# A change to a kernel

A Trainium2 kernel in raw Bass. Each change is traced through the code before it is run; then its result is given, and at the end why.

## The inputs

From the reference program:

~~~python
D_MODEL = 1024
BATCH = 1
SEQ = 256
DEPTH = 2
SSD_EXPAND = 2
SSD_INNER = SSD_EXPAND * D_MODEL
SSD_HEAD_DIM = 64
SSD_HEADS = SSD_INNER // SSD_HEAD_DIM
SSD_GROUPS = 4
SSD_STATE = 128
SSD_CONV = 5
SSD_CHUNK = 128
SSD_CONV_CH = SSD_INNER + 2 * SSD_GROUPS * SSD_STATE
DIFF_HEAD_DIM = 64
DIFF_HEADS = D_MODEL // (2 * DIFF_HEAD_DIM)
DIFF_WIDTH = DIFF_HEADS * 2 * DIFF_HEAD_DIM
Q_BLOCK = 128
ROPE_THETA = 10000.0
MEM_TOKENS = 256
CROSS_HEADS = 4
CROSS_HEAD_DIM = D_MODEL // CROSS_HEADS
CROSS_WIDTH = CROSS_HEADS * CROSS_HEAD_DIM
N_BRANCH = 3
IN_COLS = (SSD_INNER + SSD_CONV_CH + 2 * SSD_HEADS + 4 * DIFF_WIDTH
           + 2 * CROSS_WIDTH + N_BRANCH * D_MODEL)
DEEPNORM_ALPHA = (2 * DEPTH) ** 0.25
DEEPNORM_BETA = (8 * DEPTH) ** -0.25
NORM_EPS = 1e-5
N_META = 16
CONV_GROUPS = 8
CONV_GROUP_DIM = 64
D_CONV = CONV_GROUPS * CONV_GROUP_DIM
CONV_WIDTH = 3
MLA_HEADS = 8
QK_NOPE = 64
QK_ROPE = 32
V_HEAD = 64
Q_LORA = 256
KV_LORA = 128
NEG_INF = -1e30
def setup_inputs(seed=0):
    out = dict(first_inputs(seed))
    for name, value in second_inputs(seed + 1).items():
        if name != "x":
            out[name + "_2"] = value
    return out
def setup_inputs(seed=0):
    import zlib
    import numpy as np
    out = dict(_drawn_inputs(seed))
    spreads = {}
    factors = {'mem': 6.403,
     'conv_b': 8.0,
     'd_skip': 8.0,
     'ssd_norm_w': 8.0,
     'diff_lam': 8.0,
     'diff_norm_w': 8.0,
     'w_mem_kv': 6.037,
     'w_br_cross': 6.103,
     'gate_b': 8.0,
     'ln_g': 3.697,
     'ln_b': 3.611,
     'mix_b_gate_2': 8.0,
     'q_norm_g_2': 8.0,
     'kv_norm_g_2': 8.0}
    for name, (base, spread) in spreads.items():
        noise = np.random.default_rng([zlib.crc32(name.encode()), seed]).standard_normal(out[name].shape)
        drawn = base * np.exp(spread * noise) if base else spread * noise
        out[name] = __import__('jax').numpy.asarray(drawn.astype(out[name].dtype))
    for name, factor in factors.items():
        out[name] = (out[name] * factor).astype(out[name].dtype)
    return out
~~~

## The kernel

This version passes the check below. Parts that the changes do not touch are left out, as marked.

~~~python
import math
from contextlib import ExitStack
import concourse.bass as bass
from concourse import mybir
import numpy as np
F32 = mybir.dt.float32
F32R = mybir.dt.float32r
I32 = mybir.dt.int32
ACT = mybir.ActivationFunctionType
ALU = mybir.AluOpType
AXX = mybir.AxisListType.X
ds = bass.ds
P = 128
D = 1024
KT = D // P
DEPTH = 2
SEQ = 256
META = 16
TOK2 = META + SEQ
TOK_TILES = [(0, 128), (128, 128), (256, 16)]
SSD_INNER, SSD_HEADS, GROUPS, HEADS_PER_GROUP = 2048, 32, 4, 8
Z0, X0 = 0, SSD_INNER
# ... lines 23 to 30 left out
CONV_TAPS, CONV_TILES = 5, 24
DIFF_DIM, CROSS_DIM = 64, 256
ALPHA = (2 * DEPTH) ** 0.25
SUB = 4
NORM_EPS, RMS_EPS = 1e-5, 1e-6
ROPE_THETA = 10000.0
LAMBDA_INIT = [0.8 - 0.6 * math.exp(-0.3 * n) for n in range(DEPTH)]
D_FF = 2816
FT = D_FF // P
CONV2 = 512
MLA_HEADS, NOPE, ROPE, VH = 8, 64, 32, 64
QD = NOPE + ROPE
CQ2, CKV2, G2 = 3 * CONV2, 3 * CONV2 + 256, 3 * CONV2 + 256 + 128 + 32
MLA_SCALE = QD ** -0.5
NEG_INF = -1e30
PB_CONVB, PB_NORM, PB_GATE, PB_LNG, PB_LNB, PB_DNW = 0, 24, 40, 64, 72, 80
PB_ROWS = 81
PA_ROWS = CONV_TAPS * CONV_TILES
PC_LNG, PC_LNB, PC_GATE, PC_CONV, PC_QN, PC_KVN = 0, 24, 48, 64, 76, 78
PC_ROWS = 79
K_ID = 0
K_MU = K_ID + P
K_ML = K_MU + 2 * P
K_ONES = K_ML + 2 * P
K_MEAN = K_ONES + P
K_ROT = K_MEAN + P
# ... lines 57 to 59 left out
K_CAUS = K_SIN2 + TOK2
K_CAUS2 = K_CAUS + 3 * P
K_INV = K_CAUS2 + TOK2
K_EPS = K_INV + 1
K_SUB = K_EPS + 2
K_COLS = K_SUB + P
PARAM_LOADS = 1 + DEPTH * 18
RAW = 2
PARTS = 4
UNIT_INC = 32
LO_CREDIT = 3
SETUP_H = 15
L1_Q, L1_H = 42, 80
A_Q, B_Q, C_Q, D_Q = 0, 16, 32, 40
A_H, B_H, C_H, D_H = 0, 32, 64, 76
BASE2_Q, BASE2_H = DEPTH * L1_Q, SETUP_H + DEPTH * L1_H
L2_Q, L2_H = 46, 92
DN_Q = 11
M1_Q, M3_Q, M4_Q, M5_Q, F2_Q = 17, 21, 25, 27, 29
M1_H, M3_H, M4_H, M5_H, F2_H = 26, 34, 54, 62, 66
SCRATCH = 10368
DOWN_KT = (8, 8, 6)
TWO_PI = 2 * math.pi
# ... lines 83 to 85 left out
MAGIC = 12582912.0
PI_DOWN = 3.1415925
# ... lines 88 to 97 left out
    def rot(first, width, n):
        m = np.zeros((n, n), np.float32)
        h = width // 2
        for s in range(first, n, width):
            for i in range(h):
                m[s + h + i, s + i] = -1.0
                m[s + i, s + h + i] = 1.0
        return m
# ... lines 106 to 111 left out
        at = NOPE + h * (ROPE // 2)
# ... lines 113 to 121 left out
def build(nc, a):
    ctx = ExitStack()
    with ctx:
        def sb(name, shape, dt=F32):
            return ctx.enter_context(nc.sbuf_tensor(name, shape, dt))
        def sem(name):
            return ctx.enter_context(nc.semaphore(name))
        def overlaid(name, shape):
            at = -(-nc.sbuf_base // 32) * 32
            return sb(name, shape), nc.alloc_sbuf_tensor_at(name + "_r", shape, F32R, offset=at)
# ... lines 132 to 134 left out
        const = sb("const", [P, K_COLS])
# ... lines 136 to 143 left out
        cum_rows = nc.alloc_sbuf_tensor_at("cum_rows", [P, 2 * SEQ], F32R, offset=big_at + 4 * 7168)
# ... lines 145 to 159 left out
        head_sel = sb("head_sel", [P, SSD_HEADS], F32R)
        norm_bias = sb("norm_bias", [P, KT])
        stats = sb("stats", [P, 64])
        ps = [ctx.enter_context(nc.psum_tensor(f"ps{i}", [P, 512], F32)) for i in range(8)]
        def view(buf, at, n, w):
            return buf[:, at:at + n * w].rearrange("p (n w) -> p n w", w=w)
# ... lines 166 to 184 left out
            def __init__(self, at=0):
                self.at = at
            def __call__(self, n, w):
                v = view(scratch, self.at, n, w)
                self.at += n * w
                assert self.at <= SCRATCH
                return v
# ... lines 192 to 231 left out
        b_in, c_in, cu = cut(4, TOK2), cut(4, TOK2), cut(4, TOK2 + 4)
        lat_raw, lat, lat_rs = cut(3, TOK2), cut(3, TOK2), cut(3, TOK2)
        kr_raw, kr_t, k_head = cut(1, TOK2)[:, 0, :], cut(2, TOK2), cut(2, TOK2)
        q_raw, q_head, q_t = cut(2, TOK2), cut(2, TOK2), kr_t
        v2_tok = cut(3, 2 * VH)
        s_m, s_m2 = cut(2, 3 * P), cut(2, TOK2)
        p_h, p_h2, pT = view(scratch, 0, 2, 3 * P), view(scratch, 4 * TOK2, 2, TOK2), view(scratch, 8 * TOK2, 2, 432)
        out_tok = view(big, 0, 2, D)
        inputs_in = sem("inputs_in")
        mem_in = sem("mem_in")
        tabs_in = sem("tabs_in")
        wr = [sem(f"weights_in{i}") for i in range(RAW)]
        hi_ready = sem("weights_hi_ready")
        lo_ready = sem("weights_lo_ready")
        gd = sem("tile_done")
        gf = [sem(f"bank_free{i}") for i in range(2)]
        out_done = sem("out_done")
        params_in = sem("params_in")
        names = ("x_hi_ready mem_hi_ready rope_ready x_ready dt_done dt_pre dt_exp a_ready row_done row_hi row_ready cum_ready sel_ready first_tap conv_acc "
                 "conv_tanh conv_ready xs_turned xdt_ready cb_done bc_done expo_ready decay_ready w_ready y_done "
                 "y_gated y_squared sq_added ssq_done ssd_var ssd_rs ssd_ready "
                 "rot_done qk_ready s_done s_max p_ready mix_ready mix_turned mixT_ready pv_done o_squared osum_done "
                 "o_var o_rsq att_ready dg_tanh cg_tanh cs_done cs_max cp_ready cn_ready "
                 "cturned cT_ready cpv_done cross_ready "
                 "y_hi_ready y_split merged_sum merged_hi merged_ready mean_done centred sq_ready off_done off_squared var_done var_ready rstd_ready ln_scaled bias_ready x_full "
                 "ff_tanh h_hi_ready h_ready down_part mla_weights conv2_made mla_hi lat_squared lsum_done lvar_ready lrs_ready lat_ready "
                 "krot_done kr_ready qrot_done q_ready s2_done s2_masked s2_max "
                 "lam_dot lam_exp nega_exp angles_ready p2_ready p2_norm p2_turned p2T_ready pv2_done mla_ready out_ready")
        S = {n: sem(n) for n in names.split()}
        block = ctx.enter_context(nc.Block())
        def rows(w):
            return w.rearrange("l (k p) c -> l p k c", p=P)
        W = {n: rows(a[n]) for n in ("w_in", "w_mem_kv", "w_br_ssd", "w_br_diff", "w_br_cross", "w_out",
                                     "ffn1_w_up_2", "ffn1_w_down_2", "ffn2_w_up_2", "ffn2_w_down_2", "mix_w_in_2", "w_uq_2",
                                     "w_ukv_2", "w_br_conv_2", "w_br_mla_2", "w_o_2")}
        def wcols(name, l, k0, nk, c, n):
            return W[name][ds(l, 1), :, k0:k0 + nk, ds(c, n)].rearrange("l p k c -> p (l k) c")
        @block.sync
        def _(sp):
            sp.dma_start(const[:, :], a["constants"]).then_inc(tabs_in, 16)
            sp.dma_start(x_tok, a["x"][0].rearrange("(t p) d -> p t d", p=P)).then_inc(inputs_in, 16)
            sp.dma_start(meta_tok[0:META, 0, :], a["meta_tokens_2"]).then_inc(inputs_in, 16)
            sp.dma_start(mem_tok, a["mem"][0].rearrange("(t p) d -> p t d", p=P)).then_inc(mem_in, 16)
            def load(dst, src):
                sp.dma_start(dst, src).then_inc(params_in, 16)
            def spread(src, n):
                return src.unsqueeze(0).to_broadcast([P, n])
            load(pos_i, spread(a["positions"][0], SEQ))
            for l in range(DEPTH):
# ... lines 281 to 298 left out
            def unit(Q, u, l, *pieces):
                moves = [(raw[:, u % RAW, k0:k0 + nk, c0:c0 + n], wcols(name, l, wk, nk, c, n)) for k0, nk, c0, n, name, wk, c in pieces]
                sp.wait_ge(lo_ready, 4 * Q + 2 * u + (LO_CREDIT - 2))
                for dst, src in moves:
                    sp.dma_start(dst, src).then_inc(wr[u % RAW], 16)
            def cols(Q, u, l, name, c, wk=0, nk=KT):
                h = nk // 2
                unit(Q, u, l, (h, nk - h, 0, 2 * P, name, wk + h, c), (0, h, 0, 2 * P, name, wk, c))
            def halves(Q, u, l, name, c, c2):
                unit(Q, u, l, (0, KT, 0, P, name, 0, c), (0, KT, P, P, name, 0, c2))
            with sp.Fori(0, DEPTH) as l:
                L = l * L1_Q
                with sp.Fori(0, GROUPS) as g:
                    Q = L + g * 4 + A_Q
# ... lines 313 to 319 left out
                with sp.Fori(0, 4) as i:
                    Q = L + i * 4 + B_Q
# ... lines 322 to 324 left out
                with sp.Fori(0, 4) as i:
                    Q = L + i * 2 + C_Q
# ... lines 327 to 332 left out
            def feed_forward(l, Q, up, down):
                with sp.Fori(0, FT // 2) as i:
                    for u in range(2):
                        cols(Q + i, u, l, up, u * D_FF + i * 256)
                with sp.Fori(0, 2) as i:
                    for u in range(6):
                        cols(Q + i * 3 + DN_Q, u, l, down, (u // 3) * 256 + i * 512, (u % 3) * 8, DOWN_KT[u % 3])
            with sp.Fori(0, DEPTH) as l:
                L = l * L2_Q + BASE2_Q
# ... lines 342 to 346 left out
                with sp.Fori(0, 4) as i:
                    Q = L + i + M3_Q
# ... lines 349 to 360 left out
            for slot in range(RAW):
                sp.wait_ge(lo_ready, 4 * (BASE2_Q + DEPTH * L2_Q) + 2 * slot + 1)
                sp.sem_inc(wr[slot], UNIT_INC)
            for t in range(2):
                for b in range(2):
                    sp.wait_ge(gf[b], BASE2_H + DEPTH * L2_H + t + 2)
                sp.dma_start(a["out"][0, t * P:(t + 1) * P, :], out_tok[:, t, :]).then_inc(out_done, 16)
            sp.wait_ge(out_done, 32)
        @block.gpsimd
        def _(pool):
            def add_bias(NL, n):
                pool.wait_ge(S["bias_ready"], NL + 1)
                for o in range(KT):
                    pool.wait_ge(S["x_ready"], NL * KT + KT + o + 1)
                    x = xT[:, o, TOK2 - n:TOK2]
                    m = pool.tensor_tensor(x, x, norm_bias[:, o:o + 1].to_broadcast([P, n]), ALU.add)
                m.then_inc(S["x_full"], 1)
            with pool.Fori(0, DEPTH) as l:
                pool.memset(y_sum, 0.0)
                with pool.Fori(0, 4 * GROUPS // 2) as p:
                    for t in range(2):
                        pool.drain()
                        pool.wait_ge(S["y_squared"], l * 16 + p * 2 + t + 1)
                        pool.tensor_tensor(y_sum, y_sum, y_sq[:, t, :], ALU.add).then_inc(S["sq_added"], 1)
                add_bias(l, SEQ)
            with pool.Fori(0, 3 * DEPTH) as n:
                add_bias(n + DEPTH, TOK2)
        @block.tensor
        def _(pe):
            mm = pe.matmul
            def bank(T, k):
                pe.wait_ge(gf[k % 2], T + k // 2 + 1)
            def tile(T, k, out, pairs):
                bank(T, k)
                n = len(pairs)
                for j, (w, x) in enumerate(pairs):
                    m = mm(out, w, x, start=(j == 0), stop=(j == n - 1))
                return m.then_inc(gd, 1)
            def read(T, k):
                pe.wait_ge(gf[k % 2], T + k // 2 + 2)
            def split(Q, p):
                pe.wait_ge(lo_ready, 4 * Q + p + 1 + LO_CREDIT)
            def passes(out, s, j, x, xj, first, last):
                wh, wl, xh, xl = w_hi[:, s, j, :], w_lo[:, s, j, :], x[0][:, xj, :], x[1][:, xj, :]
                mm(out, wh, xh, start=first, stop=False)
                mm(out, wh, xl, start=False, stop=False)
                return mm(out, wl, xh, start=False, stop=last)
            def proj(Q, T, k, p, x, n=SEQ, j0=0, nk=KT):
                bank(T, k)
                split(Q, p)
                for j in range(j0, j0 + nk):
                    m = passes(ps[k % 2][:, 0:n], p % PARTS, j, x, j, j == j0, j == j0 + nk - 1)
                return m.then_inc(gd, 1)
# ... lines 414 to 417 left out
            def mean_part(T, o, n):
                read(T, o)
                m = mm(ps[2][:, 0:n], const[:, K_SUB:K_SUB + P], xT[:, o, TOK2 - n:TOK2], start=(o == 0), stop=(o == SUB - 1))
                if o == SUB - 1:
                    m.then_inc(S["mean_done"], 1)
            def square_part(NL, o, n):
                pe.wait_ge(S["sq_ready"], NL * 6 + (o // 2 + 1 if o < SUB else o - 1))
                m = mm(ps[3][:, 0:n], const[:, K_MEAN:K_MEAN + P], squares[:, o, 0:n], start=(o == 0), stop=(o == KT - 1))
                if o == KT - 1:
                    m.then_inc(S["var_done"], 1)
            def off_part(T, o, n):
                read(T, o)
                m = mm(ps[4][:, 0:n], const[:, K_MEAN:K_MEAN + P], xT[:, o, TOK2 - n:TOK2], start=(o == SUB), stop=(o == KT - 1))
                if o == KT - 1:
                    m.then_inc(S["off_done"], 1)
# ... lines 433 to 435 left out
            def turn(srcs):
                nonlocal k
                pe.wait_ge(gf[k % 2], k // 2 + 1)
                at = 0
                for s in srcs:
                    r, c = s.shape
                    m = pe.transpose(ps[k % 2][0:c, at:at + r], s, const[0:r, K_ID:K_ID + r])
                    at += r
                m.then_inc(gd, 1)
                k += 1
# ... lines 446 to 458 left out
            with pe.Fori(0, DEPTH) as l:
                L, LH = l * L1_Q, l * L1_H + SETUP_H
                def dt_tiles():
                    pe.wait_ge(S["x_full"], l + 1)
                    for t in range(2):
                        for j in range(KT):
                            m = mm(ps[2 + t][:, 0:64], xT[:, j, META + t * P:META + (t + 1) * P],
                                   w_dt[:, ds(l, 1), j, :].rearrange("p a c -> p (a c)"), start=(j == 0), stop=(j == KT - 1))
                        m.then_inc(S["dt_done"], 1)
                def cumulate():
                    pe.wait_ge(S["a_ready"], l + 1)
                    for d, t, parts in ((0, 0, ((tri_le, 0),)), (0, 1, ((ones, 0), (tri_le, 1))),
                                        (1, 1, ((tri_ge, 1),)), (1, 0, ((ones, 1), (tri_ge, 0)))):
                        c = slice(d * SSD_HEADS, (d + 1) * SSD_HEADS)
                        for j, (w, src) in enumerate(parts):
                            mm(ps[4][:, t * 64 + d * SSD_HEADS:t * 64 + (d + 1) * SSD_HEADS], w, a_tok[:, src, c],
                               start=(j == 0), stop=(j == len(parts) - 1))
                    fwd, bwd = slice(0, SSD_HEADS), slice(SSD_HEADS, 2 * SSD_HEADS)
                    rows_out = ps[7][0:SSD_HEADS, :]
                    mm(rows_out[:, 0:SEQ], a_tok[:, 0, fwd], mu, start=True, stop=False)
                    mm(rows_out[:, P:SEQ], a_tok[:, 1, fwd], tri_le, start=False, stop=True)
                    mm(rows_out[:, SEQ:2 * SEQ], a_tok[:, 1, bwd], ml, start=True, stop=False)
                    mm(rows_out[:, SEQ:SEQ + P], a_tok[:, 0, bwd], tri_ge, start=False, stop=True).then_inc(S["row_done"], 1)
                for g in range(GROUPS):
                    Q, T, G = L + g * 4 + A_Q, LH + g * 8 + A_H, l * GROUPS + g
                    if g == 0:
                        pe.wait_ge(S["x_ready"], l * KT + KT)
                    for k in range(9):
                        proj(Q, T, k, k, x1)
                        if g == 0 and k == 1:
                            dt_tiles()
                    if g == 0:
                        cumulate()
                    if g == 0:
                        pe.wait_ge(S["cum_ready"], l + 1)
                        pe.wait_ge(S["row_ready"], l + 1)
                    pe.wait_ge(S["conv_ready"], G * 6 + 4)
                    for t in range(2):
                        for j in range(4):
                            m = pe.transpose(ps[4 + 3 * t][:, j * P:(j + 1) * P], xbc[:, j, t * P:(t + 1) * P], ident)
                        m.then_inc(S["xs_turned"], 1)
                    pe.wait_ge(S["conv_ready"], G * 6 + 6)
                    for t in range(2):
                        m = mm(ps[6][:, t * SEQ:(t + 1) * SEQ], xbc[:, 4, t * P:(t + 1) * P], xbc[:, 5, :], start=True, stop=True)
                    m.then_inc(S["cb_done"], 1)
                    def spread_rows(j):
                        if j >= 2:
                            pe.wait_ge(S["expo_ready"], G * 8 + j - 1)
                        h = g * HEADS_PER_GROUP + j
                        sel = head_sel[0:64, h:h + 1].to_broadcast([64, P])
                        mm(ps[2 + j % 2][:, :], sel, cum_rows[0:64, :], start=True, stop=True).then_inc(S["bc_done"], 1)
                    def head_pair(p):
                        if p >= 2:
                            pe.wait_ge(S["y_gated"], G * 4 + p - 1)
                        if p == 0:
                            pe.wait_ge(S["xdt_ready"], G + 1)
                        pe.wait_ge(S["w_ready"], G * 8 + 2 * p + 2)
                        b = ps[4 + 2 * (p % 2)]
                        for n, (d, t, w, q) in enumerate(((0, 0, slice(0, 256), slice(0, SEQ)), (0, 1, slice(256, 384), slice(P, SEQ)),
                                                          (1, 0, slice(384, 512), slice(0, P)), (1, 1, slice(512, 768), slice(0, SEQ)))):
                            for e in range(2):
                                j = 2 * p + e
                                m = mm(b[e * 64:(e + 1) * 64, q], x_dt[:, 2 * d + t, j * 64:(j + 1) * 64], decay[:, j % 4, w],
                                       start=(n == 0), stop=(n == 3), skip_group_check=True)
                                if n == 3:
                                    m.then_inc(S["y_done"], 1)
                    spread_rows(0)
                    spread_rows(1)
                    for j in range(HEADS_PER_GROUP):
# ... lines 528 to 533 left out
                def square_sum():
                    pe.wait_ge(S["sq_added"], l * 16 + 16)
                    mm(ps[5][:, 0:SEQ], ones, y_sum, start=True, stop=True).then_inc(S["ssq_done"], 1)
                for i in range(4):
                    Q, T, N = L + i * 4 + B_Q, LH + i * 8 + B_H, l * 4 + i
                    def token_tile(k, p, t, x):
                        bank(T, k)
                        split(Q, p + 1)
                        out = ps[k % 2][:, 0:SEQ].rearrange("p (a c) -> p a c", a=2)
                        s = p % PARTS
                        for j in range(KT):
                            xh, xl = [v[:, j, t * P:(t + 1) * P] for v in x]
                            wh, wl = w_hi[:, s:s + 2, j, :], w_lo[:, s:s + 2, j, :]
                            mm(out, xh, wh, start=(j == 0), stop=False)
                            mm(out, xh, wl, start=False, stop=False)
                            m = mm(out, xl, wh, start=False, stop=(j == KT - 1))
                        m.then_inc(gd, 1)
# ... lines 551 to 619 left out
                with pe.Fori(0, 4) as i:
                    Q, T = L + i * 2 + C_Q, LH + i * 3 + C_H
# ... lines 622 to 664 left out
            def first_pair(Q, T, x, ready):
                for o in range(2):
                    bank(T, o)
                    split(Q, o)
                for j in range(KT):
                    pe.wait_ge(S["x_ready"], ready + j + 1)
                    m = [passes(ps[o][:, 0:TOK2], o, j, x, j, j == 0, j == KT - 1) for o in range(2)]
                for o in range(2):
                    m[o].then_inc(gd, 1)
# ... lines 674 to 707 left out
            with pe.Fori(0, DEPTH) as l:
                L, LH, NL = l * L2_Q + BASE2_Q, l * L2_H + BASE2_H, l * 3 + DEPTH
                feed_forward(l * 2, L, LH, NL)
                Q, T = L + M1_Q, LH + M1_H
# ... lines 712 to 723 left out
                with pe.Fori(0, 4) as i:
                    pe.wait_ge(S["lat_ready"], l + 1)
                    pe.wait_ge(S["kr_ready"], l + 1)
                    Q, T, N = L + i + M3_Q, LH + i * 5 + M3_H, l * 4 + i
# ... lines 728 to 776 left out
                with pe.Fori(0, 2) as i:
                    pe.wait_ge(S["mla_ready"], l * 4 + 5)
                    Q, T = L + i + M4_Q, LH + i * 4 + M4_H
# ... lines 780 to 785 left out
            T = BASE2_H + DEPTH * L2_H
# ... lines 787 to 793 left out
        def _(act):
            def fn(out, in_, f, **kw):
                return act.activation(out, in_, f, **kw)
            def copy(out, in_, scale=1.0):
                return act.activation(out, in_, ACT.Copy, scale=scale)
            def done(T, k):
                act.wait_ge(gd, T * 2 + k + 1)
            def split(Q, p):
                if p % 2 == 0:
                    act.wait_ge(wr[p // 2 % RAW], (Q + p // PARTS + 1) * UNIT_INC)
                copy(w_hi[:, p % PARTS, :, :], raw[:, p // 2 % RAW, :, (p % 2) * P:(p % 2 + 1) * P]).then_inc(hi_ready, 1)
            def split_after(Q, T, k, p):
                done(T, k)
                split(Q, p)
            def first_squares(NL, b_col, params, n):
                copy(norm_bias[:, :], params[:, ds(b_col, KT)]).then_inc(S["bias_ready"], 1)
                c = slice(TOK2 - n, TOK2)
                for h in range(2):
                    act.wait_ge(S["centred"], NL * 2 + h + 1)
                    t = slice(2 * h, 2 * h + 2)
                    fn(squares[:, t, 0:n], xT[:, t, c], ACT.Square).then_inc(S["sq_ready"], 1)
            def square(T, o, n):
                act.wait_ge(gf[o % 2], T + o // 2 + 2)
                fn(squares[:, o, 0:n], xT[:, o, TOK2 - n:TOK2], ACT.Square).then_inc(S["sq_ready"], 1)
            def layer_norm(T, NL, eps, n):
                c = slice(TOK2 - n, TOK2)
                for o in (6, 7):
                    square(T, o, n)
                act.wait_ge(S["off_done"], NL + 1)
                fn(off2[:, 0:n], ps[4][:, 0:n], ACT.Square).then_inc(S["off_squared"], 1)
                act.wait_ge(S["var_ready"], NL + 1)
                fn(rstd_in[:, 0:n], rstd[:, 0:n], ACT.Sqrt, bias=const[:, K_EPS + eps:K_EPS + eps + 1]).then_inc(S["rstd_ready"], 1)
                for o in range(KT):
                    act.wait_ge(S["ln_scaled"], NL * KT + o + 1)
                    fn(x_hi[:, o, c], xT[:, o, c], ACT.Identity, bias=norm_bias[:, o:o + 1]).then_inc(S["x_hi_ready"], 1)
            taps, pb_, pc_ = [t[:, :, :].rearrange("p l n -> p (l n)") for t in (pa_all, pb_all, pc_all)]
            k = 0
            for c, n in ((META, SEQ), (0, META)):
                for f in range(KT):
                    done(0, k)
                    copy(xT[:, f, c:c + n], ps[k % 2][:, 0:n]).then_inc(gf[k % 2], 1)
                    k += 1
            for b in range(2):
                act.wait_ge(gf[b], k // 2 + 1)
            for f in range(KT):
                done(0, k)
                copy(mem_hi[:, f, :], ps[k % 2][:, 0:SEQ]).then_inc(S["mem_hi_ready"], 1)
                k += 1
            for h in range(2):
                copy(x_hi[:, 4 * h:4 * h + 4, :], xT[:, 4 * h:4 * h + 4, :]).then_inc(S["x_hi_ready"], 4)
            act.wait_ge(params_in, 16 * PARAM_LOADS)
            fn(neg_a[:, :, :], neg_a[:, :, :], ACT.Exp).then_inc(S["nega_exp"], 1)
            for r in (0, SSD_HEADS):
                m = copy(head_sel[r:r + SSD_HEADS, :], const[r:r + SSD_HEADS, K_ID + r:K_ID + r + SSD_HEADS])
            m.then_inc(S["sel_ready"], 1)
            act.wait_ge(S["lam_dot"], 1)
            fn(stats[:, 4:8], stats[:, 0:4], ACT.Exp).then_inc(S["lam_exp"], 1)
            for dst, pieces in ((pa_all, ((0, PA_ROWS, 0.5),)),
                                (pb_all, ((PB_CONVB, PB_NORM, 0.5), (PB_NORM, PB_GATE, 1.0), (PB_GATE, PB_LNG, 0.5), (PB_LNG, PB_ROWS, 1.0))),
                                (pc_all, ((0, PC_GATE, 1.0), (PC_GATE, PC_CONV, 0.5), (PC_CONV, PC_ROWS, 1.0)))):
                for l in range(DEPTH):
                    done(0, k)
                    for lo, hi, s in pieces:
                        m = copy(dst[:, l, lo:hi], ps[k % 2][:, lo:hi], s)
                    m.then_inc(gf[k % 2], 1)
                    k += 1
            act.wait_ge(S["angles_ready"], 1)
            fn(sinT[:, :], red[:, 0, :], ACT.Sin)
            fn(cosT[:, :], red[:, 1, :], ACT.Sin).then_inc(S["rope_ready"], 1)
            for p in range(PARTS):
                split(0, p)
            with act.Fori(0, DEPTH) as l:
                L, LH = l * L1_Q, l * L1_H + SETUP_H
                for g in range(GROUPS):
                    Q, T, G = L + g * 4 + A_Q, LH + g * 8 + A_H, l * GROUPS + g
                    def conv_tanh(j):
                        act.wait_ge(S["conv_acc"], G * 6 + j + 1)
                        if j >= 2:
                            act.wait_ge(S["conv_ready"], G * 6 + j - 1)
                        fn(xbc_t[:, j % 2, :], xbc[:, j, :], ACT.Tanh).then_inc(S["conv_tanh"], 1)
# ... lines 874 to 876 left out
                    for j in range(6):
                        done(T, j)
                        copy(conv_in[:, j, 2:2 + SEQ], ps[j % 2][:, 0:SEQ]).then_inc(gf[j % 2], 1)
                        act.drain()
                        first = g * 4 + j if j < 4 else g + 16 + 4 * (j - 4)
                        fn(xbc[:, j, :], conv_in[:, j, 0:SEQ], ACT.Identity, scale=taps[:, ds(l * PA_ROWS + first, 1)],
                           bias=pb_[:, ds(l * PB_ROWS + first + PB_CONVB, 1)]).then_inc(S["first_tap"], 1)
                        split(Q, j + 4)
                        if j:
                            conv_tanh(j - 1)
                        if g == 0 and j == 2:
                            act.wait_ge(S["dt_pre"], l + 1)
                            fn(dt_x[:, 2, :], dt_x[:, 1, :], ACT.Exp).then_inc(S["dt_exp"], 1)
                    def z_tile(j):
                        done(T, 6 + j)
                        copy(z_silu[:, j, :], ps[j % 2][:, 0:SEQ])
                        if j >= 2:
                            act.wait_ge(S["conv_ready"], G * 6 + j + 3)
                        fn((z_t if j < 2 else xbc_t)[:, j % 2, :], ps[j % 2][:, 0:SEQ], ACT.Tanh, scale=0.5).then_inc(gf[j % 2], 1)
                        split(Q, 6 + j + 4)
# ... lines 897 to 900 left out
                    if g == 0:
                        act.wait_ge(S["row_done"], l + 1)
                        copy(cum_rows[0:SSD_HEADS, :], ps[7][0:SSD_HEADS, :]).then_inc(S["row_hi"], 1)
                        copy(cum_tok[:, :, :].rearrange("p t h -> p (t h)"), ps[4][:, 0:2 * 64]).then_inc(S["cum_ready"], 1)
                        act.drain()
                    cuts = ((0, 0, slice(0, 256), slice(0, 256)), (0, 1, slice(256, 384), slice(128, 256)),
                            (1, 0, slice(384, 512), slice(256, 384)), (1, 1, slice(512, 768), slice(256, 512)))
                    def decays(j):
                        act.wait_ge(S["bc_done"], G * 8 + j + 1)
                        for d, t, to, of in cuts:
                            at = d * SSD_HEADS + g * HEADS_PER_GROUP + j
                            m = fn(expo[:, j % 2, to], ps[2 + j % 2][:, of], ACT.Relu, scale=-1.0, bias=cum_tok[:, t, at:at + 1])
                        m.then_inc(S["expo_ready"], 1)
                        act.drain()
                        if j >= 4:
                            act.wait_ge(S["y_done"], G * 8 + j - 3)
                        fn(decay[:, j % 4, :], expo[:, j % 2, :], ACT.Exp, scale=-1.0).then_inc(S["decay_ready"], 1)
                    def gate(j):
                        done(T, 10 + j)
                        fn(gate1[:, ds(g * 6 + j, 1), :].rearrange("p a s -> p (a s)"), ps[j % 2][:, 0:SEQ], ACT.Tanh, scale=0.5,
                           bias=pb_[:, ds(l * PB_ROWS + g * 6 + (PB_GATE + j), 1)]).then_inc(gf[j % 2], 1)
                        split(Q, 10 + j + 4)
                    def square_y(p):
                        act.wait_ge(S["y_gated"], G * 4 + p + 1)
                        if g or p >= 2:
                            act.wait_ge(S["sq_added"], G * 4 + p - 1)
                        fn(y_sq[:, p % 2, :], y_ssd[:, g * 4 + p, :], ACT.Square).then_inc(S["y_squared"], 1)
# ... lines 928 to 941 left out
                with act.Fori(0, 4) as i:
                    Q, T, N = L + i * 4 + B_Q, LH + i * 8 + B_H, l * 4 + i
                    def evac(k, out, scale=1.0):
                        done(T, k)
                        copy(out, ps[k % 2][:, 0:SEQ], scale).then_inc(gf[k % 2], 1)
                    for n in range(4):
                        evac(n, qk_raw[:, n, :], DIFF_DIM ** -0.5 if n < 2 else 1.0)
# ... lines 949 to 955 left out
                    def exps(h):
                        for c in range(2):
                            b = 2 * h + c
                            act.wait_ge(S["s_max"], N * 4 + b + 1)
                            for t in range(2):
                                m = fn(prob[b][:, t, :], ps[2 + b][:, t * SEQ:(t + 1) * SEQ], ACT.Exp,
                                       bias=stats[:, 2 * b + t:2 * b + t + 1], accum_out=stats[:, 8 + 2 * b + t:9 + 2 * b + t])
                            m.then_inc(S["p_ready"], 1)
# ... lines 964 to 974 left out
                    for h in range(2):
                        act.wait_ge(S["mix_turned"], N * 2 + h + 1)
                        copy(p_mixT[h].rearrange("p a b -> p (a b)"), ps[6 + h][:, :]).then_inc(S["mixT_ready"], 1)
                    for e in range(2):
                        done(T, 12 + e)
# ... lines 980 to 994 left out
                    act.wait_ge(S["cturned"], N + 1)
                    copy(pcT.rearrange("p a b -> p (a b)"), ps[5][:, :]).then_inc(S["cT_ready"], 1)
                    act.wait_ge(S["o_var"], N + 1)
                    fn(o_rs, o_rs2, ACT.Sqrt).then_inc(S["o_rsq"], 1)
                act.wait_ge(S["ssd_ready"], l + 1)
                for c in range(8):
                    if c == 2:
                        act.wait_ge(S["att_ready"], l * 4 + 5)
                        act.wait_ge(S["cross_ready"], l * 4 + 5)
                    copy(y_hi[:, 4 * c:4 * c + 4, :], y_all[:, 4 * c:4 * c + 4, :]).then_inc(S["y_hi_ready"], 1)
                with act.Fori(0, 4) as i:
                    Q, T = L + i * 2 + C_Q, LH + i * 3 + C_H
                    for p, k in ((4, 0), (5, 1), (6, 0), (7, 1), (8, 2), (9, 3), (10, 4), (11, 5)):
                        split_after(Q, T, k, p)
                    act.wait_ge(S["merged_sum"], l * 4 + i + 1)
                    copy(x_hi[:, ds(i * 2, 2), META:TOK2], m_sum).then_inc(S["merged_hi"], 1)
                for o in range(KT):
                    split_after(L + D_Q, LH + D_H, o, o + 4)
# ... lines 1013 to 1018 left out
            def feed_forward(f, Q, T, NL, b_col):
                with act.Fori(0, FT // 2) as i:
# ... lines 1021 to 1024 left out
                    for j in range(2):
                        split_after(Q + i, T + i * 2, 2 + j, j + 6)
                        act.wait_ge(gf[j], T + i * 2 + 3)
                        copy(h_hi[:, ds(i * 2 + j, 1), :].rearrange("p a s -> p (a s)"), ff_h[:, j, :]).then_inc(S["h_hi_ready"], 1)
                for r in range(4 * 6):
                    if r == 14:
# ... lines 1031 to 1041 left out
            with act.Fori(0, DEPTH) as l:
                L, LH, NL, row = l * L2_Q + BASE2_Q, l * L2_H + BASE2_H, l * 3 + DEPTH, l * PC_ROWS
                feed_forward(l * 2, L, LH, NL, row + PC_LNB)
                Q, T = L + M1_Q, LH + M1_H
                def evac(T, k, out, scale=1.0, m=P):
                    done(T, k)
                    copy(out, ps[k % 2][0:m, 0:TOK2], scale).then_inc(gf[k % 2], 1)
                for k in range(3):
                    evac(T, k, lat_raw[:, k, :])
# ... lines 1051 to 1065 left out
                with act.Fori(0, 4) as i:
                    Q, T, N = L + i + M3_Q, LH + i * 5 + M3_H, l * 4 + i
                    def gate(j):
                        done(T, 6 + j)
                        fn(gate2[:, ds(i * 4 + j, 1), :].rearrange("p a s -> p (a s)"), ps[j % 2][:, 0:TOK2], ACT.Tanh, scale=0.5,
                           bias=pc_[:, ds(row + i * 4 + (PC_GATE + j), 1)]).then_inc(gf[j % 2], 1)
# ... lines 1072 to 1075 left out
                    done(T, 4)
                    copy(v2_tok[:, 0, :], ps[0][:, 0:2 * VH]).then_inc(gf[0], 1)
                    done(T, 5)
                    copy(v2_tok[:, 1, :], ps[1][:, 0:2 * VH])
                    copy(v2_tok[0:META, 2, :], ps[1][0:META, 2 * VH:4 * VH]).then_inc(gf[1], 1)
                    for j in range(2):
                        gate(j)
# ... lines 1083 to 1100 left out
                    act.wait_ge(S["pv2_done"], N + 1)
                    copy(y2_hi[:, ds(i + 4, 1), :].rearrange("p a s -> p (a s)"), ps[2][:, 0:TOK2]).then_inc(S["mla_hi"], 1)
                    split(Q, 7)
                with act.Fori(0, 2) as i:
                    Q, T = L + i + M4_Q, LH + i * 4 + M4_H
                    for j in range(2):
                        for p in (2 * j, 2 * j + 1):
                            split_after(Q, T, 2 * p + 1, p + 4)
                        act.wait_ge(S["merged_sum"], l * 4 + i * 2 + (4 * DEPTH + j + 1))
                        copy(x_hi[:, ds(i * 4 + 2 * j, 2), :], m_sum2).then_inc(S["merged_hi"], 1)
                for o in range(KT):
                    split_after(L + M5_Q, LH + M5_H, o, o + 4)
# ... lines 1113 to 1119 left out
            T = BASE2_H + DEPTH * L2_H
            for k in range(4):
                done(T, k)
                copy(out_tok[:, k // 2, (k % 2) * 512:(k % 2) * 512 + 512], ps[k % 2][:, :]).then_inc(gf[k % 2], 1)
        @block.vector
        def _(v):
            tt, ts, stt = v.tensor_tensor, v.tensor_scalar, v.scalar_tensor_tensor
            taps, pb_, pc_ = [t[:, :, :].rearrange("p l n -> p (l n)") for t in (pa_all, pb_all, pc_all)]
            def done(T, k):
                v.wait_ge(gd, T * 2 + k + 1)
            def read(T, k):
                v.wait_ge(gf[k % 2], T + k // 2 + 2)
            hh_f, conv_f, mla_f = h_hi.bitcast(F32), y2_hi[:, 0:4, :].bitcast(F32), y2_hi[:, 4:8, :].bitcast(F32)
            xh_f, wh_f = x_hi[:, :, :].bitcast(F32), w_hi[:, :, :, :].bitcast(F32)
            def flat(x):
                return x.rearrange("p a s -> p (a s)")
            def wide(x, n):
                return x.unsqueeze(1).to_broadcast([P, n, x.shape[1]])
            def x_rest(h):
                t = slice(4 * h, 4 * h + 4)
                tt(x_lo[:, t, :], xT[:, t, :], xh_f[:, t, :], ALU.subtract).then_inc(S["x_ready"], 4)
            def split(Q, p):
                v.wait_ge(hi_ready, 4 * Q + p + 1)
                tt(w_lo[:, p % PARTS, :, :], raw[:, p // 2 % RAW, :, (p % 2) * P:(p % 2 + 1) * P], wh_f[:, p % PARTS, :, :],
                   ALU.subtract).then_inc(lo_ready, 1)
# ... lines 1145 to 1147 left out
            for f in range(KT):
                v.wait_ge(S["mem_hi_ready"], f + 1)
                tt(mem_lo[:, f, :], ps[f % 2][:, 0:SEQ], mem_hi[:, f, :].bitcast(F32), ALU.subtract).then_inc(gf[f % 2], 1)
            for h in range(2):
                v.wait_ge(S["x_hi_ready"], 4 * h + 4)
                x_rest(h)
            v.sem_inc(S["x_full"], 1)
# ... lines 1155 to 1192 left out
            def sum_tile(T, NL, o, scale, n):
                if o == 0:
                    v.wait_ge(S["x_full"], NL + 1)
                done(T, o)
                c, p = slice(TOK2 - n, TOK2), ps[o % 2][:, 0:n]
                if o < SUB:
                    stt(xT[:, o, c], xT[:, o, c], scale, p, ALU.mult, ALU.add).then_inc(gf[o % 2], 1)
                else:
                    tt(xT[:, o, c], xT[:, o, c], p, ALU.add).then_inc(gf[o % 2], 1)
            def centre(NL, scale, n):
                c = slice(TOK2 - n, TOK2)
                v.wait_ge(S["mean_done"], NL + 1)
                for h in range(2):
                    t = xT[:, 2 * h:2 * h + 2, c]
                    tt(t, t, wide(ps[2][:, 0:n], 2), ALU.subtract).then_inc(S["centred"], 1)
                t = xT[:, SUB:KT, c]
                stt(t, t, scale, wide(ps[2][:, 0:n], KT - SUB), ALU.mult, ALU.subtract)
                v.drain()
            def layer_norm(NL, g_col, b_col, params, n):
                c = slice(TOK2 - n, TOK2)
                def less_offset(o):
                    t = xT[:, o:o + 2, c]
                    tt(t, t, wide(ps[4][:, 0:n], 2), ALU.subtract)
# ... lines 1216 to 1225 left out
                def lower(o):
                    v.wait_ge(S["x_hi_ready"], NL * KT + KT + o + 1)
                    stt(x_lo[:, o, c], xT[:, o, c], params[:, ds(b_col + o, 1)], xh_f[:, o, c], ALU.add,
                        ALU.subtract).then_inc(S["x_ready"], 1)
                for o in range(KT):
                    stt(xT[:, o, c], xT[:, o, c], params[:, ds(g_col + o, 1)], rstd[:, 0:n], ALU.mult,
# ... lines 1232 to 1235 left out
                lower(KT - 1)
            v.wait_ge(S["rope_ready"], 1)
            for p in range(PARTS):
                split(0, p)
            with v.Fori(0, DEPTH) as l:
                L, LH = l * L1_Q, l * L1_H + SETUP_H
                def dt_exponent():
                    bias_l = flat(dt_bias[:, ds(l, 1), :])
                    for t in range(2):
                        v.wait_ge(S["dt_done"], l * 2 + t + 1)
                        tt(dt_x[:, 0, t * 64:(t + 1) * 64], ps[2 + t][:, 0:64], bias_l, ALU.add)
                    v.drain()
                    stt(dt_x[:, 1, :], dt_x[:, 0, :], -1.0, dt_x[:, 0, :], ALU.mult, ALU.min).then_inc(S["dt_pre"], 1)
                def dt_softplus():
                    nega_l = flat(neg_a[:, ds(l, 1), :])
                    v.wait_ge(S["dt_exp"], l + 1)
                    u, s, s2, p_ = dt_x[:, 2, :], dt_x[:, 4, :], dt_x[:, 5, :], dt_x[:, 6, :]
                    ts(dt_x[:, 3, :], u, 2.0, None, ALU.add)
# ... lines 1254 to 1270 left out
                    for t in range(2):
                        m = tt(a_tok[:, t, :], dt_tok[:, t, :], nega_l, ALU.mult)
                    m.then_inc(S["a_ready"], 1)
                for g in range(GROUPS):
                    Q, T, G = L + g * 4 + A_Q, LH + g * 8 + A_H, l * GROUPS + g
                    def conv(j):
                        first = g * 4 + j if j < 4 else g + 16 + 4 * (j - 4)
                        v.wait_ge(S["first_tap"], G * 6 + j + 1)
                        c = xbc[:, j, :]
                        tap = lambda n: taps[:, ds(l * PA_ROWS + first + n * CONV_TILES, 1)]
                        for n in range(1, CONV_TAPS):
                            if n > 1:
                                v.drain()
                            m = stt(c, conv_in[:, j, n:n + SEQ], tap(n), c, ALU.mult, ALU.add)
                        m.then_inc(S["conv_acc"], 1)
                    def conv_silu(j):
                        v.wait_ge(S["conv_tanh"], G * 6 + j + 1)
                        stt(xbc[:, j, :], xbc_t[:, j % 2, :], 1.0, xbc[:, j, :], ALU.add, ALU.mult).then_inc(S["conv_ready"], 1)
                    def z_silu_tile(j):
                        read(T, 6 + j)
                        stt(z_silu[:, j, :], (z_t if j < 2 else xbc_t)[:, j % 2, :], 1.0, z_silu[:, j, :], ALU.add, ALU.mult)
# ... lines 1292 to 1305 left out
                    if g == 0:
                        v.wait_ge(S["row_hi"], l + 1)
                        tt(cum_rows[SSD_HEADS:2 * SSD_HEADS, :], ps[7][0:SSD_HEADS, :], cum_rows[0:SSD_HEADS, :].bitcast(F32),
                           ALU.subtract).then_inc(S["row_ready"], 1)
                    for t in range(2):
                        v.wait_ge(S["xs_turned"], G * 2 + t + 1)
# ... lines 1312 to 1323 left out
                    def weigh(j):
                        v.wait_ge(S["decay_ready"], G * 8 + j + 1)
                        tt(decay[:, j % 4, :], decay[:, j % 4, :], cb, ALU.mult).then_inc(S["w_ready"], 1)
                    def gate_y(p):
                        v.drain()
                        v.wait_ge(S["y_done"], G * 8 + 2 * p + 2)
                        stt(y_tmp, xbc[:, p, :], skip.rearrange("p l t -> p (l t)")[:, ds(l * 16 + (g * 4 + p), 1)],
                            ps[4 + 2 * (p % 2)][:, 0:SEQ], ALU.mult, ALU.add)
                        v.drain()
                        stt(flat(y_ssd[:, ds(g * 4 + p, 1), :]), y_tmp, 0.5, z_silu[:, p, :], ALU.mult,
                            ALU.mult).then_inc(S["y_gated"], 1)
# ... lines 1335 to 1354 left out
                with v.Fori(0, 4) as i:
                    Q, T, N = L + i * 4 + B_Q, LH + i * 8 + B_H, l * 4 + i
# ... lines 1357 to 1388 left out
                    def silu_gate(k, e, t_buf, out, ready):
                        v.wait_ge(S[ready], N * 2 + e + 1)
                        stt(out[:, e, :], t_buf[:, e, :], 1.0, ps[k % 2][:, 0:SEQ], ALU.add, ALU.mult).then_inc(gf[k % 2], 1)
# ... lines 1392 to 1425 left out
                with v.Fori(0, 4) as i:
                    Q, T = L + i * 2 + C_Q, LH + i * 3 + C_H
# ... lines 1428 to 1471 left out
            with v.Fori(0, DEPTH) as l:
                L, LH, NL, row = l * L2_Q + BASE2_Q, l * L2_H + BASE2_H, l * 3 + DEPTH, l * PC_ROWS
                feed_forward(l * 2, L, LH, NL, row + PC_LNG, row + PC_LNB)
                Q, T = L + M1_Q, LH + M1_H
# ... lines 1476 to 1499 left out
                def convolve(tiles):
                    for n in range(3):
                        v.drain()
                        for k in tiles:
                            tap = pc_[:, ds(row + (PC_CONV + 4 * n + k), 1)]
                            if n == 0:
                                ts(y_conv[:, k, :], cu[:, k, 0:TOK2], tap, None, ALU.mult)
                            else:
                                stt(y_conv[:, k, :], cu[:, k, n:n + TOK2], tap, y_conv[:, k, :], ALU.mult, ALU.add)
                    v.drain()
                    t = slice(tiles[0], tiles[-1] + 1)
                    return tt(y_conv[:, t, :], y_conv[:, t, :], b_in[:, t, :], ALU.mult)
# ... lines 1512 to 1519 left out
                with v.Fori(0, 4) as i:
                    Q, N = L + i + M3_Q, l * 4 + i
# ... lines 1522 to 1554 left out
                with v.Fori(0, 2) as i:
                    Q, T = L + i + M4_Q, LH + i * 4 + M4_H
                    def merged_rest(j):
                        t = ds(i * 4 + 2 * j, 2)
                        v.wait_ge(S["merged_hi"], l * 4 + i * 2 + (4 * DEPTH + j + 1))
                        tt(x_lo[:, t, :], m_sum2, xh_f[:, t, :], ALU.subtract).then_inc(S["merged_ready"], 1)
# ... lines 1561 to 1582 left out
_INS = ["x", "mem", "positions", "w_in", "conv_w", "conv_b", "dt_bias", "a_log", "d_skip", "ssd_norm_w", "diff_lam",
# ... lines 1584 to 1587 left out
def kernel(**inputs):
# ... lines 1589 to 1592 left out
    for name in _INS:
        v = np.ascontiguousarray(inputs[name])
        arrays[f"in_{name}"] = v
        args[name] = nc.dram_tensor(f"in_{name}", v.shape, mybir.dt.from_np(v.dtype), kind="ExternalInput").ap()
    arrays["constants"] = constants()
    args["constants"] = nc.dram_tensor("constants", (P, K_COLS), F32, kind="ExternalInput").ap()
    args["out"] = nc.dram_tensor("out_0", (1, SEQ, D), F32, kind="ExternalOutput").ap()
# ... lines 1600 to 1603 left out
~~~

## The check

Each version is built for the chip and then run in the instruction-level simulator with its race detector on. The run must end, and the outputs must be finite and agree with the reference within bounds. A version can fail by a data race, a semaphore race, a deadlock, NaN or inf, wrong values, a read of memory that it has not written, or a refusal by the build. The simulator fills memory that was never written with NaN and refuses most reads of bytes that still belong to an earlier tile.

## Change 1, to the kernel above

~~~diff
--- before.py
+++ after.py
@@ -247,7 +247,7 @@
         gf = [sem(f"bank_free{i}") for i in range(2)]
         out_done = sem("out_done")
         params_in = sem("params_in")
-        names = ("x_hi_ready mem_hi_ready rope_ready x_ready dt_done dt_pre dt_exp a_ready row_done row_hi row_ready cum_ready sel_ready first_tap conv_acc "
+        names = ("x_hi_ready mem_hi_ready rope_ready x_ready dt_done dt_pre dt_exp a_ready row_done row_hi row_ready cum_ready sel_ready rows_cleared first_tap conv_acc "
                  "conv_tanh conv_ready xs_turned xdt_ready cb_done bc_done expo_ready decay_ready w_ready y_done "
                  "y_gated y_squared sq_added ssq_done ssd_var ssd_rs ssd_ready "
                  "rot_done qk_ready s_done s_max p_ready mix_ready mix_turned mixT_ready pv_done o_squared osum_done "
@@ -376,6 +376,9 @@
                     m = pool.tensor_tensor(x, x, norm_bias[:, o:o + 1].to_broadcast([P, n]), ALU.add)
                 m.then_inc(S["x_full"], 1)
             with pool.Fori(0, DEPTH) as l:
+                pool.drain()
+                pool.memset(cum_rows[2 * SSD_HEADS:P, :].bitcast(F32), 0.0).then_inc(S["rows_cleared"], 1)
+                pool.drain()
                 pool.memset(y_sum, 0.0)
                 with pool.Fori(0, 4 * GROUPS // 2) as p:
                     for t in range(2):
@@ -492,6 +495,7 @@
                     if g == 0:
                         pe.wait_ge(S["cum_ready"], l + 1)
                         pe.wait_ge(S["row_ready"], l + 1)
+                        pe.wait_ge(S["rows_cleared"], l + 1)
                     pe.wait_ge(S["conv_ready"], G * 6 + 4)
                     for t in range(2):
                         for j in range(4):
@@ -505,8 +509,8 @@
                         if j >= 2:
                             pe.wait_ge(S["expo_ready"], G * 8 + j - 1)
                         h = g * HEADS_PER_GROUP + j
-                        sel = head_sel[0:64, h:h + 1].to_broadcast([64, P])
-                        mm(ps[2 + j % 2][:, :], sel, cum_rows[0:64, :], start=True, stop=True).then_inc(S["bc_done"], 1)
+                        sel = head_sel[:, h:h + 1].to_broadcast([P, P])
+                        mm(ps[2 + j % 2][:, :], sel, cum_rows[:, :], start=True, stop=True).then_inc(S["bc_done"], 1)
                     def head_pair(p):
                         if p >= 2:
                             pe.wait_ge(S["y_gated"], G * 4 + p - 1)
@@ -843,6 +847,7 @@
                 copy(x_hi[:, 4 * h:4 * h + 4, :], xT[:, 4 * h:4 * h + 4, :]).then_inc(S["x_hi_ready"], 4)
             act.wait_ge(params_in, 16 * PARAM_LOADS)
             fn(neg_a[:, :, :], neg_a[:, :, :], ACT.Exp).then_inc(S["nega_exp"], 1)
+            copy(head_sel[2 * SSD_HEADS:P, :], const[2 * SSD_HEADS:P, K_ID:K_ID + SSD_HEADS])
             for r in (0, SSD_HEADS):
                 m = copy(head_sel[r:r + SSD_HEADS, :], const[r:r + SSD_HEADS, K_ID + r:K_ID + r + SSD_HEADS])
             m.then_inc(S["sel_ready"], 1)
~~~

### Trace

1. Hunks in order.
   - `names` gains `rows_cleared`, one more semaphore.
   - Pool, per layer: a drain, a memset of `cum_rows[64:128, :]` through a float32 bitcast with `rows_cleared` +1, then another drain.
   - PE, g == 0: waits for `rows_cleared` ≥ l+1.
   - `spread_rows`: the contraction grows from partitions 0:64 to 0:128, for both `head_sel` and `cum_rows`.
   - ACT setup: one copy fills `head_sel[64:128, 0:32]` from const columns K_ID..K_ID+31.

2. Shapes. `head_sel` is [128, 32] and `cum_rows` is [128, 512], both F32R. `sel` becomes a [128, 128] broadcast of one column, with partitions in dim 0 and step 0 only in the free dim. The output stays [128, 512] fp32, which is one 2 KiB bank of `ps[2 + j % 2]`. The Trainium skill's page on TensorE allows a 128×128 stationary and a 128×512 moving operand, so both fit.

3. What values do the new rows add? K_ID is the start of a 128-column identity, as `const[0:r, K_ID:K_ID + r]` in `turn` shows. Rows 64..127 of its columns 0..31 hold only zeros. For h = 0, 15 or 31 the old ones sit at rows h and 32+h, and every row from 64 up is 0. With zero moving data the added products are 0·0, so the sum is unchanged.

4. Is the new `head_sel` part written before its first read? The ACT copy stands before the `r in (0, SSD_HEADS)` copies, and `sel_ready` is raised on the last of these. ACT runs first in, first out, and the three outputs are disjoint. The PE waits on `cum_ready`, which ACT raises on a later instruction; the same increment covers the new rows. The copy's source arrived by the `tabs_in` DMA, whose ACT-side ordering is reached through the PE transposes that ACT has already waited for.

5. Are rows 64:128 of `cum_rows` cleared before the read? Layer 0: Pool raises `rows_cleared` to 1 on the memset itself, and PE waits for 1 before `spread_rows(0)`. Layer 1: it rises to 2 and PE waits for 2. In groups 1 to 3 nothing is rewritten: a 128-partition tile laid over those columns there would also destroy rows 0:64, which the old code needs until its last head. Only Pool increments this semaphore, and nothing clears it.

6. Can layer 1's memset meet layer 0's matmul reads? Pool reaches l = 1 only after `add_bias(0, SEQ)`, which waits for `x_ready` through 0·8+8+8 = 16. Those increments come from DVE's `lower`, after layer 0's norm, which follows the projections PE issued and completed after all spreads and reads of the branch outputs. The order is transitive, so the old readers and later overlay users are finished.

7. Could the new wait lock? At l = 0 the memset needs nothing. At l = 1 it stands behind `add_bias(0)`, whose `x_full` increment PE already awaits in `dt_tiles` as l+1 = 2. Pool's next wait, `y_squared`, comes after the memset, so no cycle forms.

8. Is layer 0's memset safe against setup? `cum_rows` lies at `big_at + 4 * 7168`, inside an overlaid region, and Pool has no wait before the first memset. The printed setup buffers `x_tok`, `meta_tok` and `mem_tok` hold 2, 1 and 2 rows of 1024 floats, about 5120 in all; packed from the start of `big` they would end below 7168. Their placement, and that of parameter staging and the angle buffers, is left out, so this remains an open exposure. No printed line places a setup access in columns 7168..7679.

9. Are the operands legal? Pool memsets SBUF, 64 partitions from 64, 4-byte elements; no PSUM is touched. ACT writes the F32R slice from float32, as it already does at rows 0 and 32. The memset writes through a float32 view of F32R memory; zero is exact in either format, and the Trainium skill does not say that a float32 write there is refused.

10. Neighbours. The drain after the memset separates it from `memset(y_sum, 0.0)`, which is another buffer. On PE the following `conv_ready` wait is untouched. Bank reuse in `spread_rows` still hangs on `expo_ready` ≥ G·8+j−1, for j = 7 in group 0 a value of 6, meaning head 5 has left that bank.

11. Weighing. The arithmetic adds only zeros, and both new halves are initialised before use. The riskiest access is the unwaited layer-0 memset in overlaid memory; its read side closes at `pe.wait_ge(S["rows_cleared"], l + 1)`, while its setup side rests on an unseen layout. The forecast is a pass, with a data race as the alternative.

Verdict before the run: it passes the check (chance of passing: 66 in 100).

### Result

The version passed the check. It also gave the right result on a Trainium2 chip.

## Why change 1 passed

A near version failed with a data race:

~~~text
RaceCondition: Serialization hazard (Pool instruction with Q7 core 4 writing SBUF partitions 64-79 then Pool instruction with Q7 core 0 writing SBUF partitions 64-79): the earlier instruction is Pool instruction #38 and engine Pool is only synchronized with Pool instructions through #30 when the current instruction issues; two Q7 cores both reading, or both writing, the same 16 SBUF partitions at the same time can corrupt data and hang the Pool engine (seen on trn2 hardware). Make the Pool engine wait for the earlier instruction's completion before it issues the current one.
Earlier instruction:
[cut]
~~~

From that version to this one:

~~~diff
--- before.py
+++ after.py
@@ -377,4 +377,5 @@
                 m.then_inc(S["x_full"], 1)
             with pool.Fori(0, DEPTH) as l:
+                pool.drain()
                 pool.memset(cum_rows[2 * SSD_HEADS:P, :].bitcast(F32), 0.0).then_inc(S["rows_cleared"], 1)
                 pool.drain()
~~~

The weak place is the Pool queue around the new memset. `cum_rows[2 * SSD_HEADS:P, :]` starts at partition 64, so its core 0 serves partitions 64-79. `y_sum` and the `add_bias` slices start at partition 0, so there core 4 serves 64-79. Two different cores therefore write the same 16 partitions in neighbouring instructions, although the buffers differ.

The near version had only the drain after the memset. Its message names core 4 writing 64-79 in Pool #38, then core 0 writing 64-79, with Pool synchronized only through #30. In the printed Pool block only the new memset starts at partition 64, and nothing precedes it in layer 0, so the message is about layer 1's memset. The last Pool writes ahead of that one are the eight `add_bias` `tensor_tensor` instructions of layer 0, as many as #31 to #38; the text naming the earlier instruction is cut. The waits in `add_bias` are on `bias_ready` and `x_ready`, which other engines raise without having waited for these eight instructions, so they do not wait for Pool's own last instructions.

The added `pool.drain()` before the memset makes Pool wait for them. The drain after it does the same before `pool.memset(y_sum, 0.0)`.

The rule comes from the message. The Trainium skill's page on the GPSIMD engine agrees that consecutive Pool instructions are no barrier between the Q7 cores. The arithmetic is unharmed, since rows 64 to 127 add only zeros. The full version passed the check and was right on the chip.

The trace in hindsight. The forecast was right, but the hazard that decides the near version was not worked through. Step 10 came closest: it noted the drain after the memset and called `y_sum` "another buffer", yet the hazard goes by partitions and cores, not by buffer. The leading `pool.drain()` was listed in step 1 and never tested. Steps 2, 3, 5 and 7 close the shape, zero sum, read order and lock from printed lines.

Step 8 left the unwaited layer-0 memset open because the setup layout is left out; the pass shows no race there in the simulator. Step 9's doubt about the float32 view closes: the build took it. Step 6's transitive order rests partly on left-out lines.

To carry over. When a Pool instruction with a new start partition is added, map each neighbouring Pool instruction's cores from its own start partition, and check that a wait for completion, such as a drain, stands on both sides wherever different cores touch the same 16 partitions, even in different buffers.
